# A change to a kernel

A Trainium2 kernel in raw Bass. Each change is traced through the code before it is run; then its result is given, and at the end why.

## The inputs

From the reference program:

~~~python
D_MODEL = 1024
BATCH = 1
SEQ = 256
DEPTH = 2
RW_HEADS = 8
RW_HEAD_DIM = 64
RW_WIDTH = RW_HEADS * RW_HEAD_DIM
RW_DECAY_LORA = 64
RW_AAA_LORA = 64
RW_GATE_LORA = 128
RW_MV_LORA = 32
RW_GN_EPS = 64e-5
SSM_HEADS = 8
SSM_HEAD_DIM = 64
SSM_INNER = SSM_HEADS * SSM_HEAD_DIM
SSM_GROUPS = 2
SSM_STATE = 128
SSM_CONV = 4
SSM_CHUNK = 128
SSM_CONV_DIM = SSM_INNER + 2 * SSM_GROUPS * SSM_STATE
SSM_NORM_GROUP = SSM_INNER // SSM_GROUPS
RET_HEADS = 8
RET_HEAD_DIM = 64
RET_WIDTH = RET_HEADS * RET_HEAD_DIM
RET_CHUNK = 128
ROPE_BASE = 10000.0
N_BRANCH = 3
BRANCH_WIDTH = 512
D_FF = 2816
N_EXPERTS = 8
TOP_K = 2
D_FF_EXPERT = 3584
N_DENSE = (DEPTH + 1) // 2
N_MOE = DEPTH // 2
RMS_EPS = 1e-6
RW_COLS = 3 * RW_WIDTH + RW_DECAY_LORA + RW_AAA_LORA + RW_GATE_LORA
SSM_COLS = SSM_INNER + SSM_CONV_DIM + SSM_HEADS
RET_COLS = 4 * RET_WIDTH
GATE_COLS = N_BRANCH * D_MODEL
IN_COLS = RW_COLS + SSM_COLS + RET_COLS + GATE_COLS
~~~

The reference program's inputs, by name, type and shape:

~~~text
x: float32 [1, 256, 1024]
norm1_w: float32 [2, 1024]
w_in: float32 [2, 1024, 8456]
rw_mu: float32 [2, 1792]
rw_w_up: float32 [2, 64, 512]
rw_w0: float32 [2, 512]
rw_a_up: float32 [2, 64, 512]
rw_a0: float32 [2, 512]
rw_g_up: float32 [2, 128, 512]
rw_k_k: float32 [2, 512]
rw_k_a: float32 [2, 512]
rw_r_k: float32 [2, 8, 64]
rw_gn_w: float32 [2, 512]
rw_gn_b: float32 [2, 512]
rw_v_down: float32 [1, 512, 32]
rw_v_up: float32 [1, 32, 512]
rw_v0: float32 [1, 512]
ssm_conv_w: float32 [2, 1024, 4]
ssm_conv_b: float32 [2, 1024]
ssm_dt_bias: float32 [2, 8]
ssm_a_log: float32 [2, 8]
ssm_d: float32 [2, 8]
ssm_norm_w: float32 [2, 512]
w_branch: float32 [2, 3, 512, 1024]
w_out: float32 [2, 1024, 1024]
norm2_w: float32 [2, 1024]
ffn_wg: float32 [1, 1024, 2816]
ffn_wu: float32 [1, 1024, 2816]
ffn_wd: float32 [1, 2816, 1024]
moe_router: float32 [1, 1024, 8]
moe_wg: float32 [1, 8, 1024, 3584]
moe_wu: float32 [1, 8, 1024, 3584]
moe_wd: float32 [1, 8, 3584, 1024]
final_norm_w: float32 [1024]
~~~

## The kernel

This version passes the check below. Parts that the changes do not touch are left out, as marked.

~~~python
from contextlib import ExitStack
import numpy as np
import concourse.bass as bass
from concourse import mybir
ALU = mybir.AluOpType
ACT = mybir.ActivationFunctionType
AX = mybir.AxisListType
F32 = mybir.dt.float32
F32R = mybir.dt.float32r
I32 = mybir.dt.int32
U32 = mybir.dt.uint32
P = 128
# ... lines 13 to 16 left out
W = 512
CT = W // P
HEADS, DH = 8, 64
# ... lines 20 to 27 left out
LEVELS = 6
# ... lines 29 to 52 left out
def first(seq, kind, ch):
    return min(i for i, x in enumerate(seq) if x[:2] == (kind, ch))
def last(seq, kind, ch):
    return max(i for i, x in enumerate(seq) if x[:2] == (kind, ch))
# ... lines 57 to 81 left out
CONSTS = [("ident", 128), ("neghalf", 1), ("ucent", 256), ("mask4", 512), ("merge", 128 * 7), ("rest", 128),
# ... lines 83 to 97 left out
def constants():
# ... lines 99 to 106 left out
    c["ident"] = np.eye(P)
# ... lines 108 to 113 left out
    c["headones"] = (s // DH == t // DH)
    c["swap"] = (s == (t ^ 1))
    half = DH // 2
    inv = (np.float32(10000.0) ** (-np.arange(half, dtype=f) / f(half))).astype(f)
    ang = np.arange(T, dtype=f)[None, :] * inv[(np.arange(P) % DH) // 2][:, None]
# ... lines 119 to 122 left out
    dec = [np.where(incl, np.exp(np.where(incl, t - s, 0) * lg[h]), 0.0) * DH ** -0.5 for h in order]
    c["decay"] = np.concatenate(dec, 1)
    c["zeta"] = np.exp((P - 1 - s) * lg[None, :]) * DH ** -0.5
    c["xi"] = np.exp((s + 1.0) * lg[None, :])
    c["headsel"] = (s // DH == np.arange(2)[None, :])
# ... lines 128 to 131 left out
PER = dict(sumsq=2, rstd=2, xn=2, hT=4,
# ... lines 133 to 139 left out
           kksq=1, kkmax=2, kkr=1, rk=1, ar=2, kb=2, v_fin=1, vtok=2, bon=1, kb_tok=2,
           AT=16, XTi=4, Xi=4, LTm=24, P1=24, Xu=20, XTc=20, XTu=4, w_tok=2, u_tok=2, S_zero=1, Sbd=2,
# ... lines 142 to 149 left out
SHARE = {name: (group, sum(PER[x] for x in names[:i]), sum(PER[x] for x in names))
         for group, names in SHARED.items() for i, name in enumerate(names)}
PARAMS = (4 * 16, 10 * 16)
def trunk(nc, t):
    ctx = ExitStack()
    with ctx:
# ... lines 156 to 164 left out
        def up(ins, name):
            group = SHARE[name][0] if name in SHARE else name
            counts[group] = counts.get(group, 0) + 1
            return ins.then_inc(sem(name), 1)
        def need(eng, name, l, k):
            _, before, per = SHARE.get(name, (name, 0, PER[name]))
            eng.wait_ge(sem(name), l * per + before + k)
# ... lines 172 to 182 left out
        v_down = sb("v_down", CT * 32)[:, :].rearrange("p (c n) -> p c n", c=CT)
# ... lines 184 to 187 left out
        yT = sb("yT", 3 * CT * T)[:, :].rearrange("p (b c t) -> p b c t", b=3, c=CT)
        finw = yT[:, 0].rearrange("p c t -> p (c t)")
        vfirst = sb("vfirst", CT * T)[:, :].rearrange("p (c t) -> p c t", c=CT)
        KB = 256
        with nc.sbuf_tensor("arena", [P, 70 * KB], F32) as arena:
# ... lines 193 to 258 left out
        r_kv = area(36, 512).rearrange("p (c n) -> p c n", c=CT)
# ... lines 260 to 262 left out
        w_ar = area(0, 2048).rearrange("p (c t s n) -> p c t s n", c=CT, t=TT, s=2)
        w_k = area(8, 1024).rearrange("p (c t) -> p c t", c=CT)
        w_b = area(12, 1024).rearrange("p (c t) -> p c t", c=CT)
        w_xm = area(16, 14 * 256).rearrange("p (c t) -> p c t", c=14)
        w_e1 = area(30, 2048).rearrange("p (c t s n) -> p c t s n", c=CT, t=TT, s=2)
        w_e2 = area(38, 1024).rearrange("p (c t) -> p c t", c=CT)
        w_a = area(42, 1024).rearrange("p (c t) -> p c t", c=CT)
        w_kk = area(46, 1024).rearrange("p (c t) -> p c t", c=CT)
        w_sq = area(50, 1024).rearrange("p (c t) -> p c t", c=CT)
        w_lw = area(54, 1024).rearrange("p (t n) -> p t n", t=TT)
        w_g = area(58, 1024).rearrange("p (t n) -> p t n", t=TT)
        w_vt = area(62, 1024).rearrange("p (t n) -> p t n", t=TT)
        w_S = area(66, 512).rearrange("p (c n) -> p c n", c=CT)
        w_vd = area(68, 256)
        w_AT = area(16, 4096).rearrange("p (h q n) -> p h q n", h=8, q=4)
        w_LT = area(32, 1024).rearrange("p (h n) -> p h n", h=8)
        w_X = area(36, 1024).rearrange("p (h n) -> p h n", h=8)
        w_XT = area(40, 1024).rearrange("p (h n) -> p h n", h=8)
        w_P1 = area(44, 1024).rearrange("p (h n) -> p h n", h=8)
        w_kt = area(48, 512)
        w_bt = area(50, 512)
        w_w = area(52, 512)
# ... lines 285 to 300 left out
        y_h = split[:, at + 6144:at + 7168].rearrange("p (c t) -> p c t", c=CT)
        y_l = split[:, at + 7168:at + 8192].rearrange("p (c t) -> p c t", c=CT)
# ... lines 303 to 324 left out
        def open_bank(pe, pool, name, sig, l, k):
            b = base[pool] + turn[pool] % 4
            turn[pool] += 1
            if b in left:
                need(pe, *left[b])
            left[b] = (sig, l, k)
            filled[b] += 1
            where[name] = (b, filled[b])
            return psum[b]
        def full(mm, name):
            mm.then_inc(sem(f"full{where[name][0]}"), 1)
# ... lines 336 to 339 left out
        def bank(eng, name):
            b, n = where[name]
            if name in used_says:
                eng.wait_ge(sem("q_used"), used_says[name] + 1)
            else:
                eng.wait_ge(sem(f"full{b}"), n)
            return psum[b]
# ... lines 347 to 366 left out
        def _(pe):
            mm, tr = nc.tensor.matmul, nc.tensor.transpose
            ident = cst("ident")
            def spent(n, name):
                spent_by[n] = (f"full{where[name][0]}", where[name][1])
            def norm(n):
                banks = [open_bank(pe, "G", ("xT", n, j), "hT", n, j + 1) for j in range(4)]
                for tt in range(TT):
                    need(pe, "xn", n, tt + 1)
                    for j, b in enumerate(banks):
                        for i in range(2):
                            m = tr(b[:, i * T + tt * P:i * T + tt * P + P],
                                   xn[:, tt, (2 * j + i) * P:(2 * j + i + 1) * P], ident)
# ... lines 380 to 393 left out
            def pairs(l, key, jobs):
                w = view(use_slab(pe, key), 256 if len(jobs) == 1 else W)
                for n, (name, sig, k) in enumerate(jobs):
                    b = open_bank(pe, "G", name, sig, l, k)
                    full(channel_pair(b, w, 2 * P * n), name)
                spent(len(slabs) - 1, name)
            def tiles(l, key, names, sig, k0):
                w = view(use_slab(pe, key))
                for tt in range(TT):
                    b = open_bank(pe, "G", names[tt], sig, l, k0 + tt + 1)
                    full(token_tile(b, w, tt), names[tt])
                spent(len(slabs) - 1, names[-1])
            def turn_y(l, i, src, sig, k):
                per = 4 if i == 1 else 1
                k0 = {1: 0, 2: 8, 0: 10}[i]
                for tt in range(TT):
                    need(pe, sig, l, tt + 1)
                    b = open_bank(pe, "A", ("yT", l, i, tt), "yT", l, k0 + per * (tt + 1))
                    for c in range(CT):
                        m = tr(b[:, c * P:(c + 1) * P], src[:, tt, c * P:(c + 1) * P], ident)
# ... lines 414 to 416 left out
            def ssm(l):
# ... lines 418 to 429 left out
                for i, (mask, tt) in enumerate((("incl", 0), ("incl", 1), ("rest", 0))):
                    lhs = cst("rest") if mask == "rest" else cst("mask4", 1, 128)
                    m = mm(b[:, 8 * i:8 * i + 8], lhs, a_tok[:, 8 * tt:8 * tt + 8], start=True, stop=True)
# ... lines 433 to 452 left out
                for tt in range(TT):
                    b = open_bank(pe, "A", ("xst", l, tt), "xs_tok", l, tt + 1)
                    for c in range(CT):
                        m = tr(b[:, c * P:(c + 1) * P], s_xbc[:, c, tt * P:(tt + 1) * P], ident)
                    full(m, ("xst", l, tt))
                b = open_bank(pe, "A", ("bt", l), "b_tok", l, 1)
                for g in range(2):
                    m = tr(b[:, g * P:(g + 1) * P], s_xbc[:, 4 + g, 0:P], ident)
# ... lines 461 to 470 left out
                for tt in range(TT):
# ... lines 472 to 474 left out
                    for h in range(HEADS):
                        m = mm(b[:, h * DH:(h + 1) * DH], s_G[:, tt, h, :], s_xdt[:, tt, h * DH:(h + 1) * DH],
# ... lines 477 to 494 left out
            def retention(l):
# ... lines 496 to 510 left out
                for c in range(CT):
                    m = tr(b[:, c * P:(c + 1) * P], r_qk[:, 4 + c, 0:P], ident)
# ... lines 513 to 516 left out
                for c in range(CT):
# ... lines 518 to 520 left out
                for tt in range(TT):
                    need(pe, "scT", l, 2 * tt + 2)
                    b = open_bank(pe, "A", ("ry", l, tt), "ry_used", l, tt + 1)
                    for h in range(HEADS):
                        m = mm(b[:, h * DH:(h + 1) * DH], r_sc[:, tt, h % 2, h // 2, :],
                               r_v[:, tt, h * DH:(h + 1) * DH], start=True, stop=True)
# ... lines 527 to 530 left out
                for c in range(CT):
# ... lines 532 to 545 left out
                    spent(len(slabs) - 1, ("gate", l, i, half, tt))
            def rwkv(l):
                for s in (1, 2):
                    rwkv_in(l, s)
                pe.wait_ge(sem("params"), PARAMS[l])
                need(pe, "xw_tanh", l, 1)
                for tt in range(TT):
                    b = open_bank(pe, "A", ("lw", l, tt), "lwz", l, tt + 1)
                    full(mm(b[:, :], w_xm[0:64, 12, tt * P:(tt + 1) * P], wa_up[0:64, :], start=True, stop=True),
                         ("lw", l, tt))
                for j in range(2):
                    b = open_bank(pe, "A", ("a", l, j), "a_sig", l, 2 * j + 2)
                    for i in range(2):
                        c = 2 * j + i
                        m = mm(b[:, i * T:(i + 1) * T], wa_up[64:128, c * P:(c + 1) * P], w_xm[64:128, 12, :],
                               start=True, stop=True)
                    full(m, ("a", l, j))
                need(pe, "xg_sig", l, 1)
                for tt in range(TT):
                    b = open_bank(pe, "A", ("g", l, tt), "gtok", l, tt + 1)
                    full(mm(b[:, :], w_xm[:, 13, tt * P:(tt + 1) * P], g_up[:, :], start=True, stop=True), ("g", l, tt))
                need(pe, "lw", l, 2)
                for c in range(CT):
                    b = open_bank(pe, "A", ("cum", l, c), "e2", l, c + 1)
                    for tt in range(TT):
                        m = mm(b[:, tt * T:(tt + 1) * T], w_lw[:, tt, c * P:(c + 1) * P], cst("ucent"),
                               start=True, stop=True)
                    full(m, ("cum", l, c))
                need(pe, "kksq", l, 1)
                for j in range(2):
                    b = open_bank(pe, "A", ("kks", l, j), "kkmax", l, j + 1)
                    full(mm(b[:, :], cst("headones"), w_sq[:, 2 * j:2 * j + 2, :], start=True, stop=True),
                         ("kks", l, j))
                gate(l, 0, 0, 0)
                if l > 0:
                    need(pe, "xm", l, 14)
                    b = open_bank(pe, "A", ("vd", l), "vd", 0, 1)
                    for c in range(CT):
                        m = mm(b[0:32, 0:T], v_down[:, c, :], w_xm[:, 8 + c, :], start=c == 0, stop=c == CT - 1)
                    full(m, ("vd", l))
                    need(pe, "vd", 0, 1)
                    for j in range(2):
                        b = open_bank(pe, "A", ("vu", l, j), "vsig", 0, 2 * j + 2)
                        for i in range(2):
                            c = 2 * j + i
                            m = mm(b[:, i * T:(i + 1) * T], v_up[0:32, c * P:(c + 1) * P], w_vd[0:32, :],
                                   start=True, stop=True)
                        full(m, ("vu", l, j))
                gate(l, 0, 0, 1)
                need(pe, "ar", l, 2)
                need(pe, "kb", l, 2)
                core(l, 0)
                core(l, 1)
                gate(l, 0, 1, 1)
            def rows(l):
                need(pe, "v_fin", l, 1)
                for tt in range(TT):
                    b = open_bank(pe, "A", ("vT", l, tt), "vtok", l, tt + 1)
                    for c in range(CT):
                        m = tr(b[:, c * P:(c + 1) * P], w_xm[:, 8 + c, tt * P:(tt + 1) * P], ident)
                    full(m, ("vT", l, tt))
                need(pe, "rk", l, 1)
                b = open_bank(pe, "A", ("bon", l), "bon", l, 1)
                for tt in range(TT):
                    for c in range(CT):
                        m = mm(b[:, 8 * tt + 2 * c:8 * tt + 2 * c + 2], w_sq[:, c, tt * P:(tt + 1) * P], cst("headsel"),
                               start=True, stop=True)
                full(m, ("bon", l))
                for i, src in enumerate((w_k, w_b)):
                    b = open_bank(pe, "A", ("kbt", l, i), "kb_tok", l, i + 1)
                    for c in range(CT):
                        m = tr(b[:, c * P:(c + 1) * P], src[:, c, 0:P], ident)
                    full(m, ("kbt", l, i))
            def core(l, tt):
                for h in range(HEADS):
                    c, p0 = h // 2, 64 * (h % 2)
                    b = open_bank(pe, "A", ("A", l, tt, h), "AT", l, 8 * tt + h + 1)
                    rhs = w_ar[p0:p0 + 64, c, tt, :, :]
                    mm(b[:, 0:256], w_b[p0:p0 + 64, c, tt * P:(tt + 1) * P], rhs, start=True, stop=True)
                    full(mm(b[:, 256:512], w_k[p0:p0 + 64, c, tt * P:(tt + 1) * P], rhs, start=True, stop=True),
# ... lines 626 to 654 stand in the diff
                            need(pe, "XTc", l, 10 * tt + 2 * (v - 1) + g + 1)
                        if v < LEVELS - 1:
                            name, sig, k = ("XU", l, tt, v, g), "Xu", 10 * tt + 2 * v + g + 1
                        else:
                            name, sig, k = ("XTU", l, tt, g), "XTu", 2 * tt + g + 1
                        b = open_bank(pe, "A", name, sig, l, k)
                        for i in range(4):
                            xt, p1 = w_XT[:, 4 * g + i, :], w_P1[:, 4 * g + i, :]
# ... lines 663 to 683 stand in the diff
                for h in range(HEADS):
                    m = mm(b[:, h * DH:(h + 1) * DH], w_XT[:, h, :], w_w[:, h * DH:(h + 1) * DH], start=True, stop=True)
                full(m, ("u", l, tt))
                if tt == 0:
                    gate(l, 0, 1, 0)
                need(pe, "u_tok", l, tt + 1)
                heads_product("y", "yraw", [(lambda h: w_AT[:, h, 3, :], lambda h: w_vt[:, tt, h * DH:(h + 1) * DH]),
                                            (lambda h: w_AT[:, h, 1, :], lambda h: w_u[:, h * DH:(h + 1) * DH])], 1)
                if tt == 0:
                    need(pe, "kb_tok", l, 2)
                    b = open_bank(pe, "A", ("S", l), "Sbd", l, 2)
                    for c in range(CT):
                        s = slice(c * P, (c + 1) * P)
                        mm(b[:, s], w_kt[:, s], w_vt[:, 0, s], start=True, stop=False)
                        m = mm(b[:, s], w_bt[:, s], w_u[:, s], start=False, stop=True)
                    full(m, ("S", l))
            def merge(l):
                for m, key in enumerate(MERGE_SEQ):
                    n0 = Q_MERGE[l] + 4 * m
                    use_slab(pe, (key[0], l) + key[1:])
                    if key[0] == "gate":
                        _, i, half = key
                        names = [("gate", l, i, half, tt) for tt in range(TT)]
                        bs = [open_bank(pe, "G", name, "gsig", l, 4 * i + 2 * half + tt + 1)
                              for tt, name in enumerate(names)]
                        for q in range(4):
                            if m == 0:
                                need(pe, "xl", l, q + 1)
                            for tt in range(TT):
                                last_one = split_rows(bs[tt], x_h, x_l, n0 + q, q, tt)
                            up(last_one, "q_used")
                    elif key[0] == "branch":
                        i = key[1]
                        need(pe, "yl", l, i + 1)
                        names = [("br", l, i, half, tt) for half in range(2) for tt in range(TT)]
                        bs = [open_bank(pe, "A", name, "brprod", l, 4 * i + j + 1) for j, name in enumerate(names)]
                        for q in range(4):
                            hi, lo = quarter(n0 + q)
                            for j, b in enumerate(bs):
                                half, tt = j // 2, j % 2
                                ws, ts = slice(half * W, (half + 1) * W), slice(tt * P, (tt + 1) * P)
                                mm(b[:, :], y_h[:, q, ts], hi[:, ws], start=q == 0, stop=False)
                                mm(b[:, :], y_l[:, q, ts], hi[:, ws], start=False, stop=False)
                                last_one = mm(b[:, :], y_h[:, q, ts], lo[:, ws], start=False, stop=q == 3)
                            up(last_one, "q_used")
                    else:
                        half = key[1]
                        if half == 0:
                            turn_merged(l)
                        names = [("out", l, half, tt) for tt in range(TT)]
                        bs = [open_bank(pe, "G", name, "xmix", l, 2 * tt + half + 1) for tt, name in enumerate(names)]
                        if half == 0:
                            for q in range(4):
                                need(pe, "ml", l, q + 1)
                                for tt in range(TT):
                                    last_one = split_rows(bs[tt], x_h, x_l, n0 + q, q, tt)
                                up(last_one, "q_used")
                        else:
                            for q in range(4):
                                last_one = split_rows(bs[0], x_h, x_l, n0 + q, q, 0)
                            full(last_one, names.pop(0))
                            for q in range(4):
                                up(split_rows(bs[1], x_h, x_l, n0 + q, q, 1), "q_used")
                    for name in names:
                        full_once_used(name, n0 + 3)
                    spent_by[len(slabs) - 1] = ("q_lo", n0 + 4)
                    if m == 0:
                        turn_y(l, 0, w_o, "yrw", 0)
            def quarter(n):
                need(pe, "q_lo", 0, n + 1)
                return ring(n)
            def split_rows(b, x_high, x_low, n, q, tt):
                hi, lo = quarter(n)
                ts = slice(tt * P, (tt + 1) * P)
                for k in range(2):
                    kt, ws = 2 * q + k, slice(k * W, (k + 1) * W)
                    mm(b[:, :], x_high[:, kt, ts], hi[:, ws], start=kt == 0, stop=False)
                    mm(b[:, :], x_low[:, kt, ts], hi[:, ws], start=False, stop=False)
                    m = mm(b[:, :], x_high[:, kt, ts], lo[:, ws], start=False, stop=kt == KT - 1)
                return m
            def turn_merged(l):
                for j in range(4):
                    need(pe, "merged", l, 6 if j < 2 else 8)
                    b = open_bank(pe, "G", ("mT", l, j), "ml", l, j + 1)
                    for i in range(2):
                        for tt in range(TT):
                            m = tr(b[:, i * T + tt * P:i * T + tt * P + P],
                                   xn[:, tt, (2 * j + i) * P:(2 * j + i + 1) * P], ident)
                    full(m, ("mT", l, j))
            def dense():
# ... lines 774 to 777 left out
                for n, (kind, ch, q) in enumerate(DENSE_SEQ, Q_DENSE):
# ... lines 779 to 781 left out
                    if kind != "d":
# ... lines 783 to 790 left out
                        for k in range(per):
                            kt = q * per + k
                            for c in range(cols // P):
                                out = psum[b0 + c // 2][:, (c % 2) * T:(c % 2 + 1) * T]
                                a = slice(k * cols + c * P, k * cols + (c + 1) * P)
                                mm(out, hi[:, a], hTh[:, kt, :], start=kt == 0 and c % 2 == 0, stop=False,
                                   skip_group_check=True)
                                mm(out, hi[:, a], hTl[:, kt, :], start=False, stop=False, skip_group_check=True)
                                m = mm(out, lo[:, a], hTh[:, kt, :], start=False, stop=kt == KT - 1,
                                       skip_group_check=True)
# ... lines 801 to 841 left out
            def gates_of(g, par):
                pe.wait_ge(sem("m_xf"), 2 * g + 2)
                for tt in range(TT):
                    m = tr(psum[6][:, tt * P:(tt + 1) * P], e_G[:, tt, :], ident)
# ... lines 846 to 853 left out
            def experts(p):
# ... lines 855 to 858 left out
                with pe.Fori(0, N_EXP // 2) as pair:
                    for par in range(2):
                        e = 2 * pair + (par + N_EXP * p)
                        for i, (kind, ch, q) in enumerate(MOE_SEQ):
                            for what, a in plan[i]:
                                if what == "turn":
# ... lines 865 to 869 left out
                                    for f in range(4):
                                        m = tr(psum[6 + a % 2][:, f * P:(f + 1) * P],
                                               e_h[:, a % 2, f * P:(f + 1) * P], ident)
# ... lines 873 to 928 left out
        def _(sp):
# ... lines 930 to 933 left out
            def src(key):
# ... lines 935 to 946 left out
                if k == "branch":
                    return t["w_branch"][l, key[2]].rearrange("(c p) n -> p c n", p=P), CT, D
# ... lines 949 to 962 left out
            for n, key in enumerate(slabs):
# ... lines 964 to 1009 left out
        def _(act):
            A, copy, mul = nc.scalar.activation, nc.scalar.copy, nc.scalar.mul
# ... lines 1012 to 1031 left out
            def turn_y(l, i):
                for tt in range(TT):
                    b = bank(act, ("yT", l, i, tt))
                    if i == 1:
                        for c in range(CT):
                            up(mul(yT[:, i, c, tt * P:(tt + 1) * P], b[:, c * P:(c + 1) * P], col(l, "ssmn", c)), "yT")
                    else:
                        up(copy(yT[:, i, :, tt * P:(tt + 1) * P], b[:, :].rearrange("p (c n) -> p c n", c=CT)), "yT")
            def ssm(l):
# ... lines 1041 to 1047 left out
                for j in range(4):
                    b = bank(act, ("xbc", l, j))
                    up(copy(s_raw[:, 2 * j:2 * j + 2, 3:3 + T], b[:, :].rearrange("p (c t) -> p c t", c=2)), "xbc_raw")
# ... lines 1051 to 1053 left out
                for tt in range(TT):
                    b = bank(act, ("z", l, tt))
                    up(A(s_z[:, tt, :], b[:, :], ACT.Sigmoid), "zsig")
                need(act, "cs_sb", l, 1)
                up(A(ecs, cs[:, 8:24], ACT.Exp), "cs_exp")
                def decay(q):
                    need(act, "seg", l, 4 * q + 4)
                    up(A(s_L[:, q % 2], s_L[:, q % 2], ACT.Exp), "segexp")
                decay(0)
                decay(1)
                for tt in range(TT):
                    b = bank(act, ("xst", l, tt))
                    up(copy(s_xs[:, tt, :], b[:, :]), "xs_tok")
                b = bank(act, ("bt", l))
                up(copy(s_bt, b[:, 0:T]), "b_tok")
                decay(2)
                decay(3)
                b = bank(act, ("st", l))
                up(copy(s_st, b[:, :]), "st_sb")
                turn_y(l, 1)
            def retention(l):
                for j in range(4):
                    b = bank(act, ("qk", l, j))
                    up(copy(r_raw[:, 2 * j:2 * j + 2, :], b[:, :].rearrange("p (c t) -> p c t", c=2)), "qraw")
                for tt in range(TT):
                    b = bank(act, ("rv", l, tt))
                    up(copy(r_v[:, tt, :], b[:, :]), "rv")
                for tt in range(TT):
                    b = bank(act, ("rg", l, tt))
                    up(A(r_g[:, tt, :], b[:, :], ACT.Sigmoid), "rgsig")
                need(act, "kv_zero", l, 1)
                b = bank(act, ("kv", l))[:, :].rearrange("p (c n) -> p c n", c=CT)
                for q in range(2):
                    s = slice(64 * q, 64 * q + 64)
                    up(copy(r_kv[s, :, s], b[s, :, s]), "kvbd")
                turn_y(l, 2)
            def rwkv(l):
                need(act, "raw_zero", l, 1)
                for j in range(7):
                    b = bank(act, ("rw", l, j))
                    c = RW_ORDER[j]
                    up(copy(w_raw[:, c:c + 2, 1:1 + T], b[:, :].rearrange("p (c t) -> p c t", c=2)), "rw_raw")
                    if j == 2:
                        need(act, "xm", l, 2)
                        up(A(w_xm[0:64, 12, :], w_xm[0:64, 12, :], ACT.Tanh), "xw_tanh")
                        up(A(w_xm[:, 13, :], w_xm[:, 13, :], ACT.Sigmoid), "xg_sig")
                for tt in range(TT):
                    need(act, "lwz", l, tt + 1)
                    up(A(w_lw[:, tt, :], w_lw[:, tt, :], ACT.Sigmoid), "lw")
                for j in range(2):
                    b = bank(act, ("a", l, j))
                    for i in range(2):
                        c = 2 * j + i
                        up(A(w_a[:, c, :], b[:, i * T:(i + 1) * T], ACT.Sigmoid, bias=col(l, "a0", c)), "a_sig")
                for tt in range(TT):
                    b = bank(act, ("g", l, tt))
                    up(copy(w_g[:, tt, :], b[:, :]), "gtok")
                for c in range(CT):
                    b = bank(act, ("cum", l, c))
                    up(A(w_e1[:, c], b[:, :].rearrange("p (t s n) -> p t s n", t=TT, s=2), ACT.Exp), "e1")
                    up(A(w_e2[:, c, :].rearrange("p (t n) -> p t n", t=TT),
                         b[:, :].rearrange("p (t s n) -> p t s n", t=TT, s=2)[:, :, 1, :], ACT.Exp, scale=-1.0), "e2")
                need(act, "kkmax", l, 2)
                up(A(w_sq, w_sq, ACT.Sqrt), "kkr")
                if l > 0:
                    b = bank(act, ("vd", l))
                    up(copy(w_vd[0:32, :], b[0:32, 0:T]), "vd")
                    need(act, "kb", l, 2)
                    for j in range(2):
                        b = bank(act, ("vu", l, j))
                        for i in range(2):
                            c = 2 * j + i
                            up(A(w_a[:, c, :], b[:, i * T:(i + 1) * T], ACT.Sigmoid, bias=col(l, "v0", c)), "vsig")
                for tt in range(TT):
                    b = bank(act, ("vT", l, tt))
                    up(copy(w_vt[:, tt, :], b[:, :]), "vtok")
                for i, dst in enumerate((w_kt, w_bt)):
                    b = bank(act, ("kbt", l, i))
                    up(copy(dst, b[:, :]), "kb_tok")
                for tt in range(TT):
# ... lines 1134 to 1148 stand in the diff
                    if tt:
                        need(act, "yrw", l, tt)
                    up(copy(w_y, b[:, :]), "yraw")
            def high(n, n_slab, q):
                if q == 0:
                    act.wait_ge(sem(f"slab{n_slab % SLOTS}"), 16 * (n_slab // SLOTS + 1))
                if n >= RING:
                    need(act, "q_used", 0, n - RING + 1)
                up(copy(ring(n)[0], slab_quarter(n_slab, q)), "q_hi")
            def merge(l):
                def sigmoids(i, tiles):
                    if i == 1:
                        need(act, "xl", l, 4)
                    for j in tiles:
                        if i == 2:
                            need(act, "brprod", l, j + 1)
                        b = bank(act, ("gate", l, i, j // 2, j % 2))
                        up(A((gates1 if i == 1 else gates)[:, j, :], b[:, :], ACT.Sigmoid), "gsig")
                def branch_high(i):
                    if i == 0:
                        turn_y(l, 0)
                    if i:
                        need(act, "q_used", 0, Q_MERGE[l] + 4 * MERGE_SEQ.index(("branch", i - 1)) + 4)
                    own(act, "yT")
                    up(copy(y_h, yT[:, i]), "yh")
                def merged_high():
                    for j in range(4):
                        b = bank(act, ("mT", l, j))
                        up(copy(x_h[:, 2 * j:2 * j + 2, :], b[:, :].rearrange("p (c t) -> p c t", c=2)), "mh")
                for j in range(4):
                    up(copy(x_h[:, 2 * j:2 * j + 2, :], hT[:, 2 * j:2 * j + 2, :]), "xh")
                sigmoids(0, (0, 1, 2))
                for m in range(NM):
                    high(Q_MERGE[l] + m, MERGE_SLAB0[l] + m // 4, m % 4)
                    if m == 3:
                        sigmoids(0, (3,))
                    if m == 7:
                        sigmoids(1, (0, 1))
                        branch_high(0)
                    if m == 11:
                        sigmoids(1, (2, 3))
                    if m == 15:
                        branch_high(1)
                    if m == 19:
                        sigmoids(2, (0, 1))
                    if m == 23:
                        branch_high(2)
                    if m == 27:
                        sigmoids(2, (2, 3))
                    if m == 31:
                        merged_high()
            def split_high():
                for j in range(4):
                    need(act, "hT", 1, j + 1)
                    up(copy(hTh[:, 2 * j:2 * j + 2, :], hT[:, 2 * j:2 * j + 2, :]), "hTh")
            def dense():
                tasks = {}
                for ch in range(DENSE_CH):
                    g, u = last(DENSE_SEQ, "g", ch), last(DENSE_SEQ, "u", ch)
                    tasks.setdefault(min(g + LAG, len(DENSE_SEQ) - 1), []).append(("sigmoid", ch, g))
                    tasks.setdefault(min(u + LAG + 1, len(DENSE_SEQ) - 1), []).append(("high", ch, u))
                n_slab = DENSE_SLAB0 - 1
                for n, (kind, ch, q) in enumerate(DENSE_SEQ):
                    n_slab += q == 0
                    if n:
                        high(Q_DENSE + n, n_slab, q)
                    for what, c, at_q in tasks.get(n, []):
                        for j in range(2 if c < DENSE_CH - 1 else 1):
                            if what == "sigmoid":
                                if c:
                                    need(act, "fhl", 0, 2 * c)
                                need(act, "q_used", 0, Q_DENSE + at_q + 1)
                                up(A(f_s[:, j, :], psum[j][:, :], ACT.Sigmoid), "fsig")
                            else:
                                need(act, "fhid", 0, 2 * c + j + 1)
                                up(copy(f_hh[:, c % 2, 2 * j:2 * j + 2, :].rearrange("p f t -> p (f t)"), f_s[:, j, :]),
                                   "fhh")
            def experts(p):
                def task(what, a, e, par):
                    if what == "sigmoid":
                        act.wait_ge(sem("m_used"), RING + NQ * e + last(MOE_SEQ, "g", a) + 1)
                        up(A(e_s[:, a % 2, :], psum[2 * (a % 2)][:, :], ACT.Sigmoid), "m_sig")
                    elif what == "high":
                        act.wait_ge(sem("m_turn"), 7 * e + a + 1)
                        up(copy(e_hh[:, a % 2], psum[6 + a % 2][:, :].rearrange("p (f n) -> p f n", f=4)), "m_hh")
                    elif what == "rows":
                        for half in range(2):
                            act.wait_ge(sem("m_used"), RING + NQ * e)
                            up(copy(e_y[:, half * W:(half + 1) * W], psum[4 + half][:, :]), "m_y")
# ... lines 1238 to 1241 left out
                def xhigh(g, par):
                    for j in range(2):
                        act.wait_ge(sem("m_xf"), 2 * g + j + 1)
                        up(copy(e_xh[:, par, 4 * j:4 * j + 4, :], e_xf[:, 4 * j:4 * j + 4, :]), "m_xh")
                def gates_of(g, par):
                    act.wait_ge(sem("m_gather"), 3 * g + 3)
                    up(copy(e_GT[:, par, :], psum[6][:, 0:T]), "m_gt")
# ... lines 1249 to 1251 left out
                with act.Fori(0, N_EXP // 2) as pair:
                    for par in range(2):
                        e = 2 * pair + (par + N_EXP * p)
                        for i in range(NQ):
# ... lines 1256 to 1259 left out
                            up(copy(ring(i)[0], e_raw[h % RAW][:, (i % 2) * QUARTER:(i % 2 + 1) * QUARTER]), "m_hi")
# ... lines 1261 to 1290 left out
        def _(dve):
# ... lines 1292 to 1305 left out
            def ssm(l):
# ... lines 1307 to 1374 left out
                for tt in range(TT):
                    y = s_y[:, tt, :]
                    if tt:
                        b = bank(dve, ("yo", l))
                        up(TTo(s_sq.rearrange("p (h n) -> p h n", h=8), b[:, :].rearrange("p (h n) -> p h n", h=8),
                               over(ecs[:, 0:8], DH), ALU.mult), "yo_used")
# ... lines 1381 to 1392 left out
            def retention(l):
# ... lines 1394 to 1409 left out
                up(TTo(r_kz.rearrange("p (h n) -> p h n", h=8), b[:, :].rearrange("p (h n) -> p h n", h=8),
                       over(cst("zeta"), DH), ALU.mult), "kz")
                for tt in range(TT):
# ... lines 1413 to 1417 left out
                    else:
                        b = bank(dve, ("rc", l))
                        up(TTo(yh, b[:, :].rearrange("p (h n) -> p h n", h=8), over(cst("xi"), DH), ALU.mult), "rc_used")
# ... lines 1421 to 1426 left out
                    step(TTo(yh, yh, over(r8r[:, 0:8], DH), ALU.mult))
                    up(TTo(y, y, r_g[:, tt, :], ALU.mult), "yret")
            def rwkv(l):
# ... lines 1430 to 1463 left out
                ar = w_ar.rearrange("p c t s n -> p (c t) s n")
# ... lines 1465 to 1484 left out
                for v in range(LEVELS):
                    merge_blocks(l, 0, v)
                need(dve, "S_zero", l, 1)
                b = bank(dve, ("S", l))[:, :].rearrange("p (c n) -> p c n", c=CT)
                for q in range(2):
                    s = slice(64 * q, 64 * q + 64)
                    up(TTo(w_S[s, :, s], b[s, :, s], over(sS[s, :], DH), ALU.mult), "Sbd")
                masks(l, 1)
                for v in range(LEVELS):
# ... lines 1494 to 1511 left out
            def masks(l, tt):
                for g in range(2):
                    for h in range(4 * g, 4 * g + 4):
                        b = bank(dve, ("A", l, tt, h))
                        up(TTo(w_AT[:, h].rearrange("p q n -> p (q n)"), b[:, :], cst("mask4"), ALU.mult), "AT")
                    own(dve, "AT")
                    hs = slice(4 * g, 4 * g + 4)
                    step(TTo(w_XT[:, hs, :], w_AT[:, hs, 0, :], rep(cst("merge", 0, 128), 4), ALU.mult))
                    up(TTo(w_XT[:, hs, :], w_XT[:, hs, :], rep(cst("ident"), 4), ALU.add), "XTi")
# ... lines 1521 to 1525 left out
            def merge_blocks(l, tt, v):
                for g in range(2):
                    hs = slice(4 * g, 4 * g + 4)
                    if v < LEVELS - 1:
                        b = bank(dve, ("XU", l, tt, v, g))
                        if v == 0:
                            need(dve, "Xi", l, 2 * tt + g + 1)
                        up(TTo(w_X[:, hs, :], w_X[:, hs, :], b[:, :].rearrange("p (h n) -> p h n", h=4), ALU.add), "Xu")
                    else:
                        b = bank(dve, ("XTU", l, tt, g))
                        up(TTo(w_XT[:, hs, :], w_XT[:, hs, :], b[:, :].rearrange("p (h n) -> p h n", h=4), ALU.add), "XTu")
                own(dve, "Xu" if v < LEVELS - 1 else "XTu")
            def h8(ap):
                return ap.rearrange("p (h n) -> p h n", h=8)
            def centre(l, tt):
                need(dve, "yraw", l, tt + 1)
                step(V.tensor_reduce(m8[:, 0:8], h8(w_y), AX.X, ALU.add))
                step(TS(m8[:, 0:8], m8[:, 0:8], 1.0 / DH, None, ALU.mult))
                step(TTo(h8(w_y), h8(w_y), over(m8[:, 0:8], DH), ALU.subtract))
# ... lines 1545 to 1547 left out
            def group_norm(l, tt):
                step(TTo(h8(w_t), h8(w_vt[:, tt, :]), over(bons[:, 8 * tt:8 * tt + 8], DH), ALU.mult))
                need(dve, "rw_rstd", l, tt + 1)
                step(TTo(h8(w_y), h8(w_y), over(v8r[:, 0:8], DH), ALU.mult))
# ... lines 1552 to 1605 left out
            def dense():
# ... lines 1607 to 1614 left out
                for n, (kind, ch, q) in enumerate(DENSE_SEQ):
# ... lines 1616 to 1639 left out
            def route():
# ... lines 1641 to 1653 left out
                for s in tiles8:
                    for i, oh in enumerate((oh1, oh2)):
# ... lines 1656 to 1664 left out
                for tt, s in enumerate(tiles8):
                    up(TS(oh1[:, s], oh1[:, s], w1[:, tt:tt + 1], None, ALU.mult), "dve_step")
                own(dve, "dve_step")
                for tt, s in enumerate(tiles8):
# ... lines 1669 to 1675 left out
            def experts(p):
                def onehot(g, e0, par):
                    for i, src in enumerate((pos9, sel9, gate9)):
# ... lines 1679 to 1769 left out
        def _(pool):
# ... lines 1771 to 1774 left out
            def rsqrt(out, x, n, scale, eps, sig):
                step(G.tensor_scalar(out, x, scale, eps, ALU.mult, ALU.add))
                up(G.tensor_tensor(out, out, cst("neghalf").to_broadcast([P, n]), ALU.pow), sig)
# ... lines 1778 to 1781 left out
            def ssm(l):
# ... lines 1783 to 1788 left out
                for tt in range(TT):
                    need(pool, "xs_tok", l, tt + 1)
                    up(G.tensor_tensor(h8(s_xdt[:, tt, :]), h8(s_xs[:, tt, :]), over(dt_tok[:, 8 * tt:8 * tt + 8], DH),
# ... lines 1792 to 1794 left out
                up(G.tensor_tensor(h8(s_xdd), h8(s_xdt[:, 0, :]), over(ecs[:, 8:16], DH), ALU.mult), "xdd")
                for tt in range(TT):
                    up(G.tensor_tensor(h8(s_dx[:, tt, :]), h8(s_xs[:, tt, :]), over(row("dskip"), DH), ALU.mult), "dxs")
# ... lines 1798 to 1800 left out
            def retention(l):
# ... lines 1802 to 1807 left out
                for tt in range(TT):
                    need(pool, "ret_ss", l, tt + 1)
                    rsqrt(r8r[:, 0:8], r8[:, 0:8], 8, 1.0 / DH, RMS_EPS, "ret_rstd")
            def rwkv(l):
                need(pool, "yT", l, 10)
                up(G.memset(w_raw[:, :, 0:1], 0.0), "raw_zero")
                up(G.memset(w_S, 0.0), "S_zero")
                for tt in range(TT):
                    for v in range(LEVELS):
                        for g in range(2):
                            if v == 0:
                                need(pool, "AT", l, 8 * tt + 4 * g + 4)
                            else:
                                bank(pool, ("P1", l, tt, v - 1, g))
                            hs = slice(4 * g, 4 * g + 4)
                            up(G.tensor_tensor(w_LT[:, hs, :], w_AT[:, hs, 0, :], rep(cst("merge", v + 1, 128), 4),
                                               ALU.mult), "LTm")
# ... lines 1825 to 1827 left out
            def group_rsqrt(l, tt):
                need(pool, "rw_ss", l, tt + 1)
                rsqrt(v8r[:, 0:8], v8[:, 0:8], 8, 1.0 / DH, GN_EPS, "rw_rstd")
# ... lines 1831 to 1864 left out
~~~

## The check

Each version is built for the chip and then run in the instruction-level simulator with its race detector on. The run must end, and the outputs must be finite and agree with the reference within bounds. A version can fail by a data race, a semaphore race, a deadlock, NaN or inf, wrong values, a read of memory that it has not written, or a refusal by the build. The simulator fills memory that was never written with NaN and refuses most reads of bytes that still belong to an earlier tile.

## Change 1, to the kernel above

~~~diff
--- before.py
+++ after.py
@@ -626,29 +626,50 @@
                          ("A", l, tt, h))
                     if tt == 0 and h == 3:
                         rows(l)
-                for g in range(2):
+                def start(g):
                     need(pe, "XTi", l, 2 * tt + g + 1)
                     b = open_bank(pe, "A", ("X0", l, tt, g), "Xi", l, 2 * tt + g + 1)
                     for i in range(4):
                         m = tr(b[:, i * P:(i + 1) * P], w_XT[:, 4 * g + i, :], ident)
                     full(m, ("X0", l, tt, g))
+                def below(v, g):
+                    need(pe, "LTm", l, 12 * tt + 2 * v + g + 1)
+                    if v == 0:
+                        need(pe, "Xi", l, 2 * tt + g + 1)
+                    else:
+                        need(pe, "Xu", l, 10 * tt + 2 * (v - 1) + g + 1)
+                    b = open_bank(pe, "A", ("P1", l, tt, v, g), "P1", l, 12 * tt + 2 * v + g + 1)
+                    for i in range(4):
+                        m = mm(b[:, i * P:(i + 1) * P], w_LT[:, 4 * g + i, :], w_X[:, 4 * g + i, :],
+                               start=True, stop=True)
+                    full(m, ("P1", l, tt, v, g))
+                    if v:
+                        b = open_bank(pe, "A", ("XTC", l, tt, v - 1, g), "XTc", l, 10 * tt + 2 * (v - 1) + g + 1)
+                        for i in range(4):
+                            m = tr(b[:, i * P:(i + 1) * P], w_X[:, 4 * g + i, :], ident)
+                        full(m, ("XTC", l, tt, v - 1, g))
+                def heads_product(name, sig, terms, state):
+                    b = open_bank(pe, "A", (name, l, tt), sig, l, tt + 1)
+                    for c in range(CT):
+                        if tt:
+                            mm(b[:, c * P:(c + 1) * P], w_ar[:, c, tt, state, :], w_S[:, c, :], start=True, stop=False,
+                               skip_group_check=True)
+                        for h in (2 * c, 2 * c + 1):
+                            for i, (lhs, rhs) in enumerate(terms):
+                                m = mm(b[:, h * DH:(h + 1) * DH], lhs(h), rhs(h), start=(tt == 0 and i == 0),
+                                       stop=i == len(terms) - 1, skip_group_check=True)
+                    full(m, (name, l, tt))
+                start(0)
+                below(0, 0)
+                need(pe, "vtok", l, 2)
+                if tt:
+                    need(pe, "Sbd", l, 2)
+                heads_product("w", "w_tok", [(lambda h: w_AT[:, h, 2, :], lambda h: w_vt[:, tt, h * DH:(h + 1) * DH])], 0)
+                start(1)
+                below(0, 1)
                 for v in range(LEVELS):
-                    for g in range(2):
-                        need(pe, "LTm", l, 12 * tt + 2 * v + g + 1)
-                        if v == 0:
-                            need(pe, "Xi", l, 2 * tt + g + 1)
-                        else:
-                            need(pe, "Xu", l, 10 * tt + 2 * (v - 1) + g + 1)
-                        b = open_bank(pe, "A", ("P1", l, tt, v, g), "P1", l, 12 * tt + 2 * v + g + 1)
-                        for i in range(4):
-                            m = mm(b[:, i * P:(i + 1) * P], w_LT[:, 4 * g + i, :], w_X[:, 4 * g + i, :],
-                                   start=True, stop=True)
-                        full(m, ("P1", l, tt, v, g))
-                        if v:
-                            b = open_bank(pe, "A", ("XTC", l, tt, v - 1, g), "XTc", l, 10 * tt + 2 * (v - 1) + g + 1)
-                            for i in range(4):
-                                m = tr(b[:, i * P:(i + 1) * P], w_X[:, 4 * g + i, :], ident)
-                            full(m, ("XTC", l, tt, v - 1, g))
+                    for g in range(2 if v else 0):
+                        below(v, g)
                     for g in range(2):
                         need(pe, "P1", l, 12 * tt + 2 * v + g + 1)
                         if v > 0:
@@ -663,21 +684,6 @@
                             lhs, rhs = (xt, p1) if v < LEVELS - 1 else (p1, xt)
                             m = mm(b[:, i * P:(i + 1) * P], lhs, rhs, start=True, stop=True)
                         full(m, name)
-                need(pe, "vtok", l, 2)
-                def heads_product(name, sig, terms, state):
-                    b = open_bank(pe, "A", (name, l, tt), sig, l, tt + 1)
-                    for c in range(CT):
-                        if tt:
-                            mm(b[:, c * P:(c + 1) * P], w_ar[:, c, tt, state, :], w_S[:, c, :], start=True, stop=False,
-                               skip_group_check=True)
-                        for h in (2 * c, 2 * c + 1):
-                            for i, (lhs, rhs) in enumerate(terms):
-                                m = mm(b[:, h * DH:(h + 1) * DH], lhs(h), rhs(h), start=(tt == 0 and i == 0),
-                                       stop=i == len(terms) - 1, skip_group_check=True)
-                    full(m, (name, l, tt))
-                if tt:
-                    need(pe, "Sbd", l, 2)
-                heads_product("w", "w_tok", [(lambda h: w_AT[:, h, 2, :], lambda h: w_vt[:, tt, h * DH:(h + 1) * DH])], 0)
                 need(pe, "w_tok", l, tt + 1)
                 need(pe, "XTu", l, 2 * tt + 2)
                 b = open_bank(pe, "A", ("u", l, tt), "u_tok", l, tt + 1)
@@ -1134,15 +1140,17 @@
                     for g in range(2):
                         b = bank(act, ("X0", l, tt, g))
                         up(copy(w_X[:, 4 * g:4 * g + 4, :], b[:, :].rearrange("p (h n) -> p h n", h=4)), "Xi")
-                    for v in range(LEVELS):
+                        b = bank(act, ("P1", l, tt, 0, g))
+                        up(copy(w_P1[:, 4 * g:4 * g + 4, :], b[:, :].rearrange("p (h n) -> p h n", h=4)), "P1")
+                        if g == 0:
+                            b = bank(act, ("w", l, tt))
+                            up(copy(w_w, b[:, :]), "w_tok")
+                    for v in range(1, LEVELS):
                         for g in range(2):
                             b = bank(act, ("P1", l, tt, v, g))
                             up(copy(w_P1[:, 4 * g:4 * g + 4, :], b[:, :].rearrange("p (h n) -> p h n", h=4)), "P1")
-                            if v:
-                                b = bank(act, ("XTC", l, tt, v - 1, g))
-                                up(copy(w_XT[:, 4 * g:4 * g + 4, :], b[:, :].rearrange("p (h n) -> p h n", h=4)), "XTc")
-                    b = bank(act, ("w", l, tt))
-                    up(copy(w_w, b[:, :]), "w_tok")
+                            b = bank(act, ("XTC", l, tt, v - 1, g))
+                            up(copy(w_XT[:, 4 * g:4 * g + 4, :], b[:, :].rearrange("p (h n) -> p h n", h=4)), "XTc")
                     b = bank(act, ("u", l, tt))
                     up(copy(w_u, b[:, :]), "u_tok")
                     b = bank(act, ("y", l, tt))
~~~

### Trace

1. Hunks in order.
- Hunk 1, PE `core`: the old start loop becomes `start(g)` (`X0` transposes, sem `XTi` to `Xi`). The P1/XTC body becomes `below(v, g)` (`LTm`, `Xi`/`Xu`, `P1`, `XTc`, reading `w_LT`, `w_X`). `heads_product` moves up. The new order is `start(0)`, `below(0, 0)`, waits on `vtok` and `Sbd`, the `"w"` product (reads `w_AT[:, h, 2, :]`, `w_vt`, and for tt=1 `w_ar`, `w_S`), `start(1)`, `below(0, 1)`, then the level loop, which skips `below` at v=0.
- Hunk 2, PE: the old place of the `vtok` and `Sbd` waits, the helper and the `"w"` call is removed. `w_tok` and `XTu` are still waited on before `u`.
- Hunk 3, ACT: `P1` at v=0 is copied inside the `X0` loop, and `w` is copied to `w_w` after g=0. The level loop starts at 1.

2. Semaphore numbering under the new order. `P1` increments on ACT: g=0 v=0 gives 12tt+1, g=1 v=0 gives 12tt+2, then v=1 gives +3 and +4, up to +12. The PE names `12 * tt + 2 * v + g + 1`, which is the same sequence. `XTc` runs over v=1..5 with two each, which makes 10 per tt and matches `10 * tt + 2 * (v - 1) + g + 1`. `Xi` is 2tt+1, 2tt+2. `w_tok` is tt+1. All agree.

3. Can PE and ACT block each other? PE issues X0(0), P1(0,0), w, X0(1), P1(0,1), and ACT drains X0(0), P1(0,0), w, X0(1), P1(0,1). The order is identical. For tt=1, `need(pe, "Sbd", l, 2)` waits on DVE, which writes `Sbd` before `masks(l, 1)`; `XTi` 3, already awaited in `start(0)`, comes later on DVE than `Sbd`. `vtok` 2 comes from ACT copies printed ahead of its tt loop. No cycle appears.

4. What does the moved `"w"` product read, and who writes it? Its left operand is `lambda h: w_AT[:, h, 2, :]`, for `h in (2 * c, 2 * c + 1)` with c=0..3, so all of h=0..7. The writer is DVE `masks`: `up(TTo(w_AT[:, h].rearrange("p q n -> p (q n)"), b[:, :], cst("mask4"), ALU.mult), "AT")`, over `for h in range(4 * g, 4 * g + 4)`, with `XTi` raised at the end of each g. The DVE order for tt=0 is therefore AT 1..4, XTi 1, AT 5..8, XTi 2. In the old order the PE had passed `need(pe, "XTi", l, 2 * tt + 2)` before the product, which covered AT 8. Now only XTi 2tt+1 is passed, which covers AT 8tt+4. Do other waits cover heads 4..7?

5. Explicit waits before `w` at tt=0: `XTi` 1 (DVE, before AT 5), `LTm` 1, `Xi` 1, `vtok` 2. Pool raises `LTm` 1 after `need(pool, "AT", l, 8 * tt + 4 * g + 4)` with g=0, so AT 4. ACT raises `Xi` 1 after the X0(0) bank fills, which carries only what PE knew. `vtok` belongs to ACT copies of the `vT` banks. None of them reaches AT 5.

6. Implicit waits: `open_bank` does `need(pe, *left[b])` on the occupant of that bank, with `b = base[pool] + turn[pool] % 4`, so four "A" openings back. The "A" openings after `rows` at tt=0 are A4, A5, A6, A7, X0(0), P1(0,0), w, X0(1).
- X0(0) takes A4's bank and waits for AT 5.
- P1(0,0) takes A5's bank and waits for AT 6.
- w takes A6's bank and waits for AT 7.
- X0(1) takes A7's bank and waits for AT 8, but it is opened after w.
So heads 4, 5 and 6 are closed by bank turnover, and head 7 is not. At tt=1 the openings are A0..A7, X0(0), P1(0,0), w, and the waits are AT 13, 14, 15; AT 16 is again missing. The pool's starting turn does not matter, since only the distance of four counts.

7. Could anything order AT 8 before the h=7 matmul? Having waited on AT 7, the PE knows seven DVE products completed. The eighth is queued behind on DVE, and it signals `AT` 8 and later `XTi` 2. Neither is waited on by the PE, nor by ACT or Pool on a path that feeds the PE before w. The Trainium skill's overview says the engines run in parallel and synchronize only through semaphores. Thus the DVE write of `w_AT[:, 7]` and the PE read of `w_AT[:, 7, 2, :]` are unordered. This is a finding: a RAW race on SBUF, at every layer and both tt.

8. Size of the window, as a check. DVE's AT 8 covers 512 fp32 from PSUM, more than half a microsecond, and starts about when AT 7 is signalled. The w matmuls start on the same signal, and h=7 is the last of eight or more. The timing is close, so the values may come out right or stale. The stale bytes come from the arena: `w_AT` spans units 16..32, so head 7 is 30..32, where `w_e1` lay, finite at tt=0; at tt=1 it is tt=0's head 7. The lack of order does not depend on timing.

9. `w_w` written earlier by ACT. Area 52..54 lies in `w_sq` (50..54), which the PE reads for `bon` in `rows`, earlier on the PE than w. MATMULs complete in program order and ACT waits on w's full count, so that read is closed. At tt=1 the previous reader is `u` of tt=0, likewise earlier on the PE.

10. `w_P1` at v=0 is copied before X0(1). Readers at tt=0 come later. At tt=1 the last reader is the `XTU` matmul of tt=0, before P1(0,0) on the PE, so it closes. `w_LT` for v=1 is overwritten by Pool after `bank(pool, ("P1", l, tt, v - 1, g))`, still keyed to the right name.

11. `w_vt` is covered by `vtok` 2. `w_S` at tt=1 is covered by `Sbd` 2. PSUM for w: its four-back occupant A6 is drained by AT 7, and its own drain `w_tok` is recorded in `left`, so no bank conflict arises. Operands and shapes are unchanged from the old call, so no refusal by the build is indicated.

12. Weighing. The counts, queue order, banks and aliases hold. One fault stands: the `"w"` product reads head 7 of `w_AT` one `AT` increment too early, since waits reach only 8tt+7. Wrong values are possible only if the read actually wins; the unordered pair exists on every schedule. The forecast is that the race detector reports a data race between DVE's mask product for h=7 and the PE's w matmul.

Verdict before the run: it fails with a data race (chance of passing: 6 in 100).

### Result

The version failed with a data race.

~~~text
RaceCondition: Single-core race (core 0)
READ(arena) without proper synchronization with prior op WRITE(arena) which is DVE instruction #173, but this READ is only synchronized with DVE instructions through #172.
Prior Instruction I-13031 : DVE TensorTensor wait:S[s_full7]>=14 out=[dt.float32@arena_set+7680:[[17920, 128], [1, 512]]] in=[dt.float32@bank7_set:[[512, 128], [1, 512]], dt.float32@const_set+385:[[3995, 128], [1, 512]]] op=AluOpType.mult  update:S[s_AT]++1
Current Instruction I-727 :  PE Matmult out=[dt.float32@bank6_set+448:[[512, 128], [1, 64]]] in=[dt.float32@arena_set+16320:[[17920, 128], [1, 64]], dt.float32@arena_set+7936:[[17920, 128], [1, 128]]] start_tensor_calc=True stop_tensor_calc=True tile_size=(128, 128) tile_position=(0, 0)  update:S[s_full6]++1
~~~

## Trying a fix

Step 6 found this fault. Offset 7680 is 4096 + 7 * 512, head 7 of `w_AT`; the PE reads 7936, its q=2, with `w_vt` at 16320 (tt=0, h=7). DVE #173 raises AT 8, while PE waits reach only #172. The product needs `AT` 8tt+8.

~~~diff
--- before.py
+++ after.py
@@ -663,4 +663,5 @@
                 below(0, 0)
                 need(pe, "vtok", l, 2)
+                need(pe, "AT", l, 8 * tt + 8)
                 if tt:
                     need(pe, "Sbd", l, 2)
~~~

The added wait counts all eight mask products of this tt, so every `w_AT` head is written before the `"w"` matmuls. It cannot block: A4 to A7 are already issued on the PE, and the DVE needs nothing issued after `w` to reach `AT` 8tt+8. Semaphore counts and bank order stay. The remaining risk is an alias of `w_w` or `w_P1` among left-out lines; printed areas show none. Chance of passing: 91 in 100.

The patched version passed the check.

The pass confirms the race is gone for both tt and shows no second fault in the simulator; the patched version was not run on a chip. The patch cures the fault. It gives up the overlap of the first heads' `"w"` matmuls with the last mask product; a wait before h=7 inside `heads_product` would keep more of it (not tried). The forecast's "printed areas show none" is false: `w_sq = area(50, 1024)` covers `w_w`, and `w_P1` overlaps `w_a` and `w_kk`.

## Why change 1 failed

The Trainium skill's overview gives the rule: engines run in parallel and synchronize only through semaphores, so the reader needs a wait that can be met only after the last product whose output is read has finished. Before the change, `need(pe, "XTi", l, 2 * tt + g + 1)` with g=1 stood ahead of the `"w"` product and covered all eight heads. A chip could therefore read stale head 7 (not run).

The trace in hindsight. The forecast was right. Step 6 decided it, by counting four "A" openings back from w, and step 7 found no other path to AT 8. Step 5's "None of them reaches AT 5" is too strong for `Xi` 1: ACT raises it after X0(0), and the PE opens X0(0) only after AT 5, as step 6 counts. The finding does not change. The failing run showed the race at tt=0 only; the same gap at tt=1 was not reported separately. Whether the values would come out stale, left open in step 8, was not tested. Step 3 rests partly on left-out lines, since the call of `masks(l, 0)` is not printed.

To carry over. When a product over all heads is moved ahead of the second half's start wait, list the highest head it reads and compare it with the highest producer count reached by explicit waits and by bank turnover, directly or through another engine, since turnover may cover all heads but the last.
